# A change to a kernel

A Trainium2 kernel in Tile. Each change is traced through the code before it is run; then its result is given, and at the end why.

## The inputs

From the reference program:

~~~python
D_MODEL = 1024
BATCH = 1
SEQ = 256
DEPTH = 2
HEAD_DIM = 64
N_HEADS_MIX = 4
W_MIX = N_HEADS_MIX * HEAD_DIM
N_MIXERS = 4
QBLK = 128
ROPE_THETA = 500000.0
ROPE_DIMS = HEAD_DIM // 4
EPS = 1e-6
NEG = -1e30
BIG = 1e30
NSA_CMP_LEN = 32
NSA_CMP_STRIDE = 16
NSA_CMP_HIDDEN = 2 * HEAD_DIM
NSA_SEL_LEN = 64
NSA_TOPN = 16
NSA_WINDOW = 512
DIL_CONFIGS = ((128, 1), (512, 4), (2048, 16))
FOX_BIAS_INIT = 2.0
D_FF = 2816
N_EXPERTS = 8
TOP_K = 2
N_DENSE_LAYERS = (DEPTH + 1) // 2
N_MOE_LAYERS = DEPTH // 2
IN_SIZES = (W_MIX, 6 * HEAD_DIM, 3 * N_HEADS_MIX, 3 * W_MIX, 3 * W_MIX, 3 * W_MIX, N_HEADS_MIX, N_MIXERS * D_MODEL)
IN_COLS = sum(IN_SIZES)
POS_OFFSET_MAX = 4096
kernel_name = 'hybrid_nsa_dilated_stickbreak_fox_moe'
~~~

The reference program's inputs, by name, type and shape:

~~~text
x: float32 [1, 256, 1024]
c: float32 [1, 1024]
positions: int32 [1, 256]
w_ada: float32 [2, 1024, 6144]
b_ada: float32 [2, 6144]
norm_mix: float32 [2, 1024]
norm_ffn: float32 [2, 1024]
w_in: float32 [2, 1024, 7056]
qk_gain: float32 [2, 8, 64]
nsa_pe_k: float32 [2, 32, 64]
nsa_pe_v: float32 [2, 32, 64]
nsa_ck_w1: float32 [2, 2048, 128]
nsa_ck_w2: float32 [2, 128, 64]
nsa_cv_w1: float32 [2, 2048, 128]
nsa_cv_w2: float32 [2, 128, 64]
fox_bias: float32 [2, 4]
w_branch: float32 [2, 4, 256, 1024]
w_out: float32 [2, 1024, 1024]
ffn_w1: float32 [1, 1024, 2816]
ffn_w3: float32 [1, 1024, 2816]
ffn_w2: float32 [1, 2816, 1024]
router_w: float32 [1, 1024, 8]
moe_w1: float32 [1, 8, 1024, 2816]
moe_w3: float32 [1, 8, 1024, 2816]
moe_w2: float32 [1, 8, 2816, 1024]
~~~

## The kernel

This version passes the check below. Parts that the changes do not touch are left out, as marked.

~~~python
import math
from collections import deque
from contextlib import ExitStack
import numpy as np
import concourse.bass as bass
import concourse.tile as tile
from concourse import mybir
from concourse._compat import with_exitstack
F32 = mybir.dt.float32
F32R = mybir.dt.float32r
I32 = mybir.dt.int32
U32 = mybir.dt.uint32
# ... lines 13 to 33 left out
for _n, _w in (("aq", 256), ("akv", 384), ("ag", 12), ("b", 768), ("c", 768), ("d", 768), ("df", 4), ("mg", 4096)):
    _IN_OFF[_n] = _o
    _o += _w
def _cols():
# ... lines 38 to 48 left out
    mg = []
    for m in ORDER:
        mg += r(o["mg"] + m * D, D)
    return np.array(feat + tok + mg)
# ... lines 53 to 96 left out
class Stream:
    def __init__(self, nc, plan):
# ... lines 99 to 102 left out
        self.index = {}
        self.pieces = []
        self.first = {}
        for ci, (key, ap, split) in enumerate(plan):
            assert key not in self.index, key
            self.index[key] = ci
# ... lines 109 to 112 left out
        self.done = {}
# ... lines 114 to 120 left out
    def add_slots(self, pool, names, last=None):
        for n in names:
            self.limit[n] = len(self.plan) if last is None else self.index[last]
# ... lines 124 to 149 left out
    def ensure(self, upto):
        nc = self.nc
        while self.nsplit < min(upto, len(self.pieces)):
# ... lines 153 to 163 left out
            self.done[self.nsplit] = (wh[:, :hn], wl[:, :hn])
# ... lines 165 to 167 left out
    def presplit(self, key, n=2):
        self.ensure(self.first[self.index[key]] + n)
    def halves(self, key):
        p = self.first[self.index[key]]
        self.need(self.index[key])
        for h in range(2):
            self.ensure(p + h + 1 + self.look)
            yield self.done.pop(p + h)
    def both(self, key):
        p = self.first[self.index[key]]
        self.need(self.index[key])
        self.ensure(p + 1 + self.look)
        return self.done.pop(p), self.done.pop(p + 1)
    def raw(self, key):
        t, n, _ = self.loaded[self.index[key]]
        return t[:, :n]
    def raw_done(self, key):
        self._release(self.index[key])
# ... lines 186 to 191 left out
    def add(self, gen, first=False):
        self.threads.insert(0 if first else len(self.threads), [gen, 0.0, None])
# ... lines 194 to 250 left out
class Ring:
    def __init__(self, n):
        self.n, self.head, self.tail = n, 0, 0
        self.back = set()
    def take(self, k, ticket):
        if self.head + k - self.tail > self.n:
            return False
        ticket[0] = range(self.head, self.head + k)
        self.head += k
        return True
    def give(self, ticket):
        self.back.update(ticket[0])
        while self.tail in self.back:
            self.back.remove(self.tail)
            self.tail += 1
@with_exitstack
def trunk(ctx, tc, A):
    nc = tc.nc
    pe, dv, sc, gp, sy = nc.tensor, nc.vector, nc.scalar, nc.gpsimd, nc.sync
    ctx.enter_context(tc.manual_schedule())
    cpool = ctx.enter_context(tc.tile_pool(name="cpool", bufs=1))
    rpool = ctx.enter_context(tc.tile_pool(name="rpool", bufs=1))
    wpool = ctx.enter_context(tc.tile_pool(name="wpool", bufs=1))
    sm = ctx.enter_context(tc.tile_pool(name="sm", bufs=2))
    psx = ctx.enter_context(tc.tile_pool(name="psx", bufs=3, space=PSUM))
    psm = ctx.enter_context(tc.tile_pool(name="psm", bufs=2, space=PSUM))
    pst = ctx.enter_context(tc.tile_pool(name="pst", bufs=2, space=PSUM))
    psa = ctx.enter_context(tc.tile_pool(name="psa", bufs=1, space=PSUM))
    def bank(pool, name, tag):
        return pool.tile([P, 512], F32, name=name, tag=tag)
    px = lambda name: bank(psx, name, "x")
    pm = lambda name: bank(psm, name, "m")
    pt = lambda name: bank(pst, name, "t")
    pa = lambda name: bank(psa, name, "a")
    def acc_banks(name):
        return [px(f"{name}{b}") for b in range(3)] + [pa(f"{name}3")]
    plan = []
    def ko(w):
        return w.rearrange("(k p) n -> p k n", p=P)
    def add(key, ap, split=True):
        plan.append((key, ap, split))
    def add_item(it):
        k, l = it[0], it[1]
        if k == "ada":
            add(it, ko(A["w_ada"][l, it[3] * 256:(it[3] + 1) * 256, it[2] * D:(it[2] + 1) * D]), False)
        elif k == "in":
            add(it, A["w_in_tail"][l] if it[2] == 11 else A["w_in"][l, it[2]])
        elif k == "mg":
            add(it, A["w_in"][l, 11 + it[2]])
        elif k == "br":
            add(it, ko(A["w_branch"][l, ORDER[it[2]]]))
        elif k == "cw":
            add(it, A["nsa_ck_w1" if it[2] == 0 else "nsa_cv_w1"][l].rearrange("(j p) n -> p j n", p=P), False)
        elif k == "wo":
            add(it, ko(A["w_out"][l, it[2] * 256:(it[2] + 1) * 256]))
        elif k in ("w1", "w3"):
            add(it, A["ffn_" + k][0, it[2]])
        elif k == "w2":
            add(it, ko(A["ffn_w2"][0, it[2] * 256:(it[2] + 1) * 256]))
        elif k in ("e1", "e3"):
            add(it, A["moe_w1" if k == "e1" else "moe_w3"][0, l, it[2]])
        elif k == "e2":
            add(it, ko(A["moe_w2"][0, l, it[2] * 256:(it[2] + 1) * 256]))
    def seg(l, s):
        return [("ada", l, s, j) for j in range(4)]
    def with_lag(up, down):
        out = []
        for i, u in enumerate(up):
            out += list(u)
            if i:
                out.append(down[i - 1])
        return out + [down[-1]]
    mixf = {}
    for l in range(L):
        mg = [("mg", l, j) for j in range(16)]
        br = [("br", l, j) for j in range(4)]
        f = mg[0:6] + [br[0]] + mg[6:10] + [br[1]] + mg[10:14] + [br[2]] + mg[14:16] + [br[3]]
        if l == 0:
            for i, e in enumerate(seg(0, 2) + seg(0, 4) + seg(0, 3) + seg(0, 5)):
                f.insert(1 + 2 * i, e)
        mixf[l] = f
    ffn_items = with_lag([(("w1", 0, j), ("w3", 0, j)) for j in range(NF)], [("w2", 0, j) for j in range(NF)])
    pairs = [(e, j) for e in range(NE) for j in range(NF)]
    moe_items = with_lag([(("e1", e, j), ("e3", e, j)) for e, j in pairs], [("e2", e, j) for e, j in pairs])
    order = seg(0, 1) + seg(0, 0)
    spread = []
    for s_ in (1, 0, 2, 4, 3, 5):
# ... lines 338 to 345 stand in the diff
                order.append(it)
                if i and spread:
                    order.append(spread.pop(0))
        else:
            order += moe_items
    for it in order:
        add_item(it)
    st = Stream(nc, plan)
    NSLOT, NWH = 4, 3
    st.wtags = [(wpool, str(i)) for i in range(NWH)]
    st.look = NWH - 1
    cst = cpool.tile([P, NCST], F32, name="cst")
    cT = cpool.tile([P, KD], F32, name="cT")
    xT = cpool.tile([P, KD, S], F32, name="xT")
    bada = cpool.tile([P, L, 48], F32, name="bada")
    nrm = cpool.tile([P, 2, L, KD], F32, name="nrm")
    posi = cpool.tile([P, 2], I32, name="posi")
    pe_t = cpool.tile([P, L, 2, 16], F32, name="pe_t")
    cw2 = cpool.tile([P, L, 2, DH], F32, name="cw2")
    foxb = cpool.tile([P, L, NH], F32, name="foxb")
    sy.dma_start(cT, A["c"])
    st.add_slots(rpool, ["r0", "r1"])
    sy.dma_start(xT, A["x"])
    sy.dma_start(cst, A["cst"])
    st.add_slots(rpool, [f"r{i}" for i in range(2, NSLOT)])
    sc.dma_start(bada, A["b_ada"])
    sc.dma_start(nrm[:, 0], A["norm_mix"])
    sc.dma_start(nrm[:, 1], A["norm_ffn"])
    sc.dma_start(posi, A["positions"])
    def C(n, a=0, b=None):
        o, w = CST[n]
        return cst[:, o + a:o + (w if b is None else b)]
    ident = C("ident")
    idr = cpool.tile([P, P], F32R, name="idr")
    def rsqrt(y, t, a):
        dv.tensor_scalar(t.bitcast(I32), a.bitcast(I32), 1, None, op0=OP.logical_shift_right)
        dv.tensor_scalar(y.bitcast(I32), t.bitcast(I32), -1.0, float(0x5F3759DF), op0=OP.mult, op1=OP.add)
        for _ in range(3):
            dv.scalar_tensor_tensor(t, y, -0.5, y, op0=OP.mult, op1=OP.mult)
            dv.tensor_tensor(t, t, a, op=OP.mult)
            dv.scalar_tensor_tensor(y, t, 1.5, y, op0=OP.add, op1=OP.mult)
    def mm3(out, ah, al, bh, bl, start, stop):
        pe.matmul(out, ah, bh, start=start, stop=False)
        pe.matmul(out, ah, bl, start=False, stop=False)
        pe.matmul(out, al, bh, start=False, stop=stop)
    cact = cpool.tile([P, KD], F32, name="cact")
    sc.activation(cact, cT, AF.Tanh, scale=0.5)
    dv.scalar_tensor_tensor(cact, cact, 1.0, cT, op0=OP.add, op1=OP.mult)
    dv.tensor_scalar(cact, cact, 0.5, None, op0=OP.mult)
    for l in range(L):
        sc.dma_start(pe_t[:, l, 0], A["nsa_pe_k"][l])
        sc.dma_start(pe_t[:, l, 1], A["nsa_pe_v"][l])
        sc.dma_start(cw2[:, l, 0], A["nsa_ck_w2"][l])
        sc.dma_start(cw2[:, l, 1], A["nsa_cv_w2"][l])
        sc.dma_start(foxb[:, l], A["fox_bias"][l].partition_broadcast(P))
    mod = {}
    ada_ps = {}
    def ada_step(key):
        _, l, s, j = key
        w = st.raw(key).rearrange("p (k n) -> p k n", k=2)
        if j == 0:
            if "open" not in ada_ps:
                ada_ps["open"] = pa(f"ada{l}{s}")
                ada_ps["n"] = 0
            ada_ps[(l, s)] = (ada_ps["open"], ada_ps["n"])
            ada_ps["n"] += 1
        ps, half = ada_ps[(l, s)]
        for k in range(2):
            kk = 2 * j + k
            for g in range(4):
                pe.matmul(ps[32 * g:32 * (g + 1), half * 256:(half + 1) * 256],
                          cact[:, kk:kk + 1].to_broadcast([P, 32]), w[:, k, g * 256:(g + 1) * 256],
                          start=(kk == 0), stop=(kk == KD - 1), tile_position=(0, 32 * g))
        st.raw_done(key)
    def ada_fin(l, s):
        ps, half = ada_ps.pop((l, s))
        if "open" in ada_ps:
            ada_ps.pop("open")
# ... lines 424 to 433 left out
    def ada_thread(l, segs):
        for s in segs:
            ac = sm.tile([P, D], F32, name=f"adacc{l}{s}", tag="adacc", bufs=1)
            for j in range(4):
                key = ("ada", l, s, j)
                yield lambda: st.arrive.get(st.index[key], 1e9) <= wv.pe + 1.0 or wv.stuck
# ... lines 440 to 494 left out
        def feed(self, d):
            sq = sm.tile([P, S], F32, name=f"sq{self.tag}{d}", tag="sq")
            sc.activation(sq, xT[:, d, :], AF.Square)
            if d == 0:
                self.ps = pt(f"nps{self.tag}")
            self._sum(sq, d == 0, d == KD - 1)
        def finish(self, l, which):
            a = sm.tile([P, 2], F32, name="na", tag="na")
            y = sm.tile([P, 2], F32, name="ny", tag="ny")
            t = sm.tile([P, 2], F32, name="nt", tag="nt")
            dv.tensor_scalar(a, self.ps[:, 0:2], 1.0 / D, EPS, op0=OP.mult, op1=OP.add)
            rsqrt(y, t, a)
            rb = pt(f"nrb{self.tag}")
            for i in range(2):
                pe.matmul(rb[:, i * P:(i + 1) * P], y[:, i:i + 1].to_broadcast([P, P]), ident, start=True, stop=True)
            s = 0 if which == 0 else 3
            g1 = sm.tile([P, KD], F32, name="g1", tag="g1")
            dv.scalar_tensor_tensor(g1, mod[(l, s + 1)], 1.0, nrm[:, which, l], op0=OP.add, op1=OP.mult)
            sh = mod[(l, s)]
            def first(d):
                u = sm.tile([P, S], F32, name=f"u{self.tag}{d}", tag="nu", bufs=3)
                dv.scalar_tensor_tensor(u, xT[:, d, :], g1[:, d:d + 1], rb[:, :S], op0=OP.mult, op1=OP.mult)
                sc.activation(hh[:, d, :], u, AF.Identity, bias=sh[:, d:d + 1])
                return u
            us = [first(0)]
            for d in range(KD):
                if d + 1 < KD:
                    us.append(first(d + 1))
                dv.scalar_tensor_tensor(hl[:, d, :], us[d], sh[:, d:d + 1], hh[:, d, :].bitcast(F32),
                                        op0=OP.add, op1=OP.subtract)
    wv = Weave()
    def need(ci):
        wv.until(lambda: ci < st.nload)
        wv.pe = max(wv.pe, st.arrive[ci] - 2.6 * st.look)
    st.need = need
    st.clock = lambda: max(wv.pe, wv.dv)
    HALF = 2.62
    SPLIT_D, SPLIT_A = 1.14, 0.95
    cd = lambda n: 0.13 + 1.04e-3 * n
    ca = lambda n: 0.2 + 0.83e-3 * n
    def feat_chunk(key, ps, evac=(0, 0)):
        for h, (wh, wl) in enumerate(st.halves(key)):
            whv = wh.rearrange("p (k n) -> p k n", k=4)
            wlv = wl.rearrange("p (k n) -> p k n", k=4)
            for t in range(2):
                for k in range(4):
                    kk = h * 4 + k
                    mm3(ps[:, t * S:(t + 1) * S], whv[:, k, t * P:(t + 1) * P], wlv[:, k, t * P:(t + 1) * P],
                        hh[:, kk, :], hl[:, kk, :], start=(kk == 0 and t == 0), stop=(kk == KD - 1 and t == 1))
            if h == 0:
                wv.main(HALF, SPLIT_D, SPLIT_A)
    def tok_chunk(key, ps, n):
        for h, (wh, wl) in enumerate(st.halves(key)):
            whv = wh.rearrange("p (k n) -> p k n", k=4)
            wlv = wl.rearrange("p (k n) -> p k n", k=4)
            for i in range(2):
                for k in range(4):
                    kk = h * 4 + k
                    mm3(ps[:, i * 256:i * 256 + n], hh[:, kk, i * P:(i + 1) * P], hl[:, kk, i * P:(i + 1) * P],
                        whv[:, k, :], wlv[:, k, :], start=(kk == 0 and i == 0), stop=(kk == KD - 1 and i == 1))
            if h == 0:
                wv.main(HALF, SPLIT_D, SPLIT_A)
    def acc_chunk(key, ps4, xh, xl, first, last):
        for h, (wh, wl) in enumerate(st.halves(key)):
            for d in range(KD):
                mm3(ps4[d // 2][:, (d % 2) * S:(d % 2 + 1) * S], wh[:, d * P:(d + 1) * P], wl[:, d * P:(d + 1) * P],
                    xh[h], xl[h], start=(first and h == 0 and d % 2 == 0), stop=(last and h == 1 and d % 2 == 1))
            wv.main(HALF, SPLIT_D, SPLIT_A)
    def mixer(l, mb, mp):
        qk = mp.tile([P, 2, NQK], F32, name="qk")
        vt = mp.tile([P, 2, NV], F32, name="vt")
        gain = mp.tile([P, 8, DH], F32, name="gain")
        sc.dma_start(gain, A["qk_gain"][l].partition_broadcast(P))
        cqT = mp.tile([P, 2, S], F32, name="cqT", tag="qT0")
        ckT = mp.tile([P, 2, 2, S], F32, name="ckT", tag="kT0")
        ss = mp.tile([P, 2, 23], F32, name="ss")
        merged = mb.tile([P, KD, S], F32, name="merged")
        gate = mp.tile([P, 2, 12], F32, name="gate")
        g3 = gate.rearrange("p i (h g) -> p i h g", g=3)
# ... lines 574 to 580 stand in the diff
            a, b = c0, c0 + n
            if a < NQK:
                e = min(b, NQK)
                dv.tensor_copy(qk[:, :, a:e], v[:, :, 0:e - a])
                sq = mp.tile([P, 2, 256], F32, name="qsq", tag="t2k", bufs=2)
                sc.activation(sq[:, :, 0:e - a], v[:, :, 0:e - a], AF.Square)
                dv.reduce_sum(ss[:, :, a // DH:e // DH],
                              sq[:, :, 0:e - a].rearrange("p i (h d) -> p i h d", d=DH), axis=AX.X)
            if b > NQK:
                s0 = max(a, NQK)
                sc.activation(vt[:, :, s0 - NQK:b - NQK], v[:, :, s0 - a:b - a], AF.Copy)
        def norm_heads(h0, h1, rows):
            n = h1 - h0
            a = mp.tile([P, 2, 8], F32, name="ha", tag="ha", bufs=2)
            y = mp.tile([P, 2, 8], F32, name="hy", tag="hy", bufs=2)
            t = mp.tile([P, 2, 8], F32, name="ht", tag="ht", bufs=2)
            av, yv, tv = a[:, :, 0:n], y[:, :, 0:n], t[:, :, 0:n]
            dv.tensor_scalar(av, ss[:, :, h0:h1], 1.0 / DH, EPS, op0=OP.mult, op1=OP.add)
            rsqrt(yv, tv, av)
            yield (2.4, 0, 0)
            q = qk[:, :, h0 * DH:h1 * DH].rearrange("p i (h d) -> p i h d", d=DH)
            dv.tensor_tensor(q, q, yv[:, :, :, None].to_broadcast([P, 2, n, DH]), op=OP.mult)
            yield (cd(n * 128), 0, 0)
            for (r0, r1, gi) in rows:
                q = qk[:, :, r0 * DH:r1 * DH].rearrange("p i (h d) -> p i h d", d=DH)
                dv.tensor_tensor(q, q, gain[:, gi:gi + 1, :][:, None].to_broadcast([P, 2, r1 - r0, DH]), op=OP.mult)
                yield (cd((r1 - r0) * 128), 0, 0)
        def rope(h0, h1):
            n = h1 - h0
            v = qk[:, :, h0 * DH:h1 * DH].rearrange("p i (h d) -> p i h d", d=DH)
            x1, x2 = v[:, :, :, 0:8], v[:, :, :, 8:16]
            ts = [mp.tile([P, 2, 8, 8], F32, name=f"rp{j}", tag=f"rp{j}", bufs=1) for j in range(4)]
            t = [x[:, :, 0:n, :] for x in ts]
            cb = cos[:, :, None, :].to_broadcast([P, 2, n, 8])
            sb = sin[:, :, None, :].to_broadcast([P, 2, n, 8])
            dv.tensor_tensor(t[0], x1, cb, op=OP.mult)
            dv.tensor_tensor(t[1], x2, sb, op=OP.mult)
            dv.tensor_tensor(t[2], x2, cb, op=OP.mult)
            yield (3 * cd(16 * n), 0, 0)
            dv.tensor_tensor(t[3], x1, sb, op=OP.mult)
            dv.tensor_tensor(x1, t[0], t[1], op=OP.subtract)
            dv.tensor_tensor(x2, t[2], t[3], op=OP.add)
            yield (3 * cd(16 * n) + 0.3, 0, 0)
        def transp(name, srcs, tag):
            n = len(srcs)
            ps = pt("ps" + name)
            for j, f in enumerate(srcs):
                for i in range(2):
                    pe.transpose(ps[:, j * S + i * P:j * S + (i + 1) * P], f(i), ident)
            t = mp.tile([P, n, S], F32, name=name, tag=tag)
            sc.activation(t, ps[:, :n * S], AF.Copy)
            TP[name] = t
            return (0, ca(n * S), n * 0.43)
        def key_blocks(t, ps):
            gp.memset(t, 0.0)
            for j in range(2):
                r = slice(j * DH, (j + 1) * DH)
                sc.activation(t[r, :, j, :], ps[r, :].rearrange("p (a k) -> p a k", a=2), AF.Copy)
        def transp_k(name, srcs, tag):
            ps = pt("ps" + name)
            for j, f in enumerate(srcs):
                for i in range(2):
                    pe.transpose(ps[:, j * S + i * P:j * S + (i + 1) * P], f(i), ident)
            t = mp.tile([P, 2, 2, S], F32, name=name, tag=tag)
            key_blocks(t, ps)
            TP[name] = t
            return (0, 2 * ca(512), 0.86)
        def pair(c0):
            return lambda i: qk[:, i, c0:c0 + P]
        def dup(src, c0):
            def f(i):
                t = mp.tile([P, 2, DH], F32, name=f"dup{c0}_{i}", tag="dup", bufs=4)
                gp.tensor_copy(t, src[:, i, c0:c0 + DH][:, None, :].to_broadcast([P, 2, DH]))
                return t.rearrange("p a d -> p (a d)")
            return f
        def scores(name, q, k, kshared=None):
            tk = [None]
            yield lambda: rx.take(3, tk)
            s0 = px(name + "s0")
# ... lines 660 to 669 left out
        def softmax(name, m0, m1, gate=None, out=None):
            s0, s1, tk = cm.pop("S" + name)
            if out is None:
                kp = [None]
                yield lambda: rP.take(1, kp)
# ... lines 675 to 691 left out
            for a in range(2):
# ... lines 693 to 695 left out
                if a == 1:
                    rx.give(tk)
# ... lines 698 to 702 left out
            if gate is not None:
                s2 = su.rearrange("p (i h) -> p i h", i=2)
                dv.tensor_tensor(s2, s2, gate, op=OP.mult)
# ... lines 706 to 712 left out
        def stick(name):
            s0, s1, tk = cm.pop("S" + name)
            ku, kp = [None], [None]
            yield lambda: rP.take(1, ku)
            yield lambda: rP.take(1, kp)
            U = mp.tile([P, 1552], F32, name="U" + name, tag="Pm", bufs=2)
            Pm = mp.tile([P, 1552], F32, name="P" + name, tag="Pm", bufs=2)
            t0 = Pm[:, 0:512].rearrange("p (h k) -> p h k", h=NH)
            t1 = Pm[:, 512:1536].rearrange("p (h k) -> p h k", h=NH)
            u0 = U[:, 0:516].rearrange("p (h k) -> p h k", h=NH)
            u1 = U[:, 516:1544].rearrange("p (h k) -> p h k", h=NH)
            gp.memset(u0[:, :, P:P + 1], 1.0)
            gp.memset(u1[:, :, S:S + 1], 1.0)
            sc.activation(t0, s0.rearrange("p (h k) -> p h k", h=NH), AF.Tanh, scale=0.0625)
            yield (0, ca(512), 0)
            for a in range(2):
                sc.activation(t1[:, 2 * a:2 * a + 2, :], s1[a].rearrange("p (h k) -> p h k", h=2), AF.Tanh, scale=0.0625)
                yield (0, ca(512), 0)
            rx.give(tk)
            Mb = C("M")[:, None, :].to_broadcast([P, NH, P])
            zb = C("zero", 0, 1)
            for t, u, w in ((t0, u0, P), (t1, u1, S)):
                dv.tensor_scalar(u[:, :, 0:w], t, -0.5, 0.5, op0=OP.mult, op1=OP.add)
                dv.tensor_tensor(u[:, :, w - P:w], u[:, :, w - P:w], Mb, op=OP.max)
                yield (cd(512) + cd(4 * w) * 0.6, 0, 0)
                for h in range(NH):
                    dv.tensor_tensor_scan(u[:, h, 0:w][:, ::-1], u[:, h, 0:w][:, ::-1], zb.to_broadcast([P, w]), 1.0,
                                          op0=OP.mult, op1=OP.add)
                    if h % 2:
                        yield (2 * cd(w), 0, 0)
                for a in range(2):
                    hs = slice(2 * a, 2 * a + 2)
                    dv.tensor_tensor(t[:, hs], u[:, hs, 1:w + 1], u[:, hs, 0:w], op=OP.subtract)
                yield (2 * cd(2 * w), 0, 0)
            rP.give(ku)
            cm["P" + name] = (t0, t1, kp)
        def pT(name):
            p0, p1, kp = cm.pop("P" + name)
            kt = [None]
            yield lambda: rT.take(1, kt)
            yield "sync"
            t = mp.tile([P, 1536], F32, name="T" + name, tag="PT", bufs=2)
            for a in range(2):
                ps = pt(f"t{name}{a}")
                for b in range(2):
                    h = 2 * a + b
                    pe.transpose(ps[:, b * S:b * S + P], p0[:, h, :], ident)
                    pe.transpose(ps[:, b * S + P:b * S + S], p1[:, h, 0:P], ident)
                sc.activation(t[:, a * 512:(a + 1) * 512], ps, AF.Copy)
                yield (0, ca(512), 0.86)
            ps = pt(f"t{name}2")
            for h in range(NH):
                pe.transpose(ps[:, h * P:(h + 1) * P], p1[:, h, P:S], ident)
            sc.activation(t[:, 1024:1536], ps, AF.Copy)
            rP.give(kp)
            yield (0, ca(512), 0.86)
            cm["T" + name] = (t[:, 0:1024].rearrange("p (h q) -> p h q", h=NH),
                              t[:, 1024:1536].rearrange("p (h q) -> p h q", h=NH), kt)
        def pv(mi, name, parts, extra=None):
            ko_ = [None]
            yield lambda: rO.take(1, ko_)
            yield "sync"
            ps = pt("o" + name)
            n_mm = 0
            for p in range(2):
                for i in range(2):
                    for j in range(2):
                        h = 2 * p + j
                        out = ps[j * DH:(j + 1) * DH, p * S + i * P:p * S + (i + 1) * P]
                        ops = []
                        for (t0, t1, _), v in parts:
                            ops.append((v(0, h), t0[:, h, i * P:(i + 1) * P]))
                            if i:
                                ops.append((v(1, h), t1[:, h, :]))
                        if extra is not None:
                            ops.append(extra(h, i))
                        for n, (lh, rh) in enumerate(ops):
                            pe.matmul(out, lh, rh, start=(n == 0), stop=(n == len(ops) - 1), tile_position=(0, j * DH))
                        n_mm += len(ops)
            for (_, _, kt), _ in parts:
                rT.give(kt)
            oh = mb.tile([P, 512], F32R, name="oh" + name, tag="oh", bufs=2)
            ol = mb.tile([P, 512], F32R, name="ol" + name, tag="ol", bufs=2)
            sc.activation(oh, ps, AF.Copy)
            dv.tensor_tensor(ol, ps, oh.bitcast(F32), op=OP.subtract)
# ... lines 798 to 803 stand in the diff
            yield "sync"
# ... lines 805 to 810 stand in the diff
                v = ps[:, kv * S:(kv + 1) * S].rearrange("p (c j r) -> p c j r", c=16, j=8)
                for par in range(2):
                    r = slice(par * DH, (par + 1) * DH)
                    for jh in range(2):
                        dv.tensor_tensor(blk[r, jh * 8:jh * 8 + 8, 0:15],
                                         v[r, jh:jh + 15, :, par].rearrange("p c j -> p j c"),
                                         pe_t[r, l, kv, jh * 8:jh * 8 + 8][:, :, None].to_broadcast([DH, 8, 15]),
                                         op=OP.add)
                cm[("blk", kv)] = blk
            yield (8 * 0.3, 0, 0.86)
        def compress_hidden(kv):
            w = st.raw(("cw", l, kv)).rearrange("p (j n) -> p j n", j=16)
            blk = cm[("blk", kv)]
            ps = pt(f"ch{kv}")
            for r in range(4):
                for g in range(4):
                    j = 4 * r + g
                    pe.matmul(ps[32 * g:32 * (g + 1), 0:P], blk[:, j, :], w[:, j, :], start=(r == 0), stop=(r == 3),
                              tile_position=(0, 32 * g))
            st.raw_done(("cw", l, kv))
            t = mp.tile([P, P], F32, name=f"chs{kv}", tag="chs", bufs=2)
            dv.tensor_copy(t, ps[:, 0:P])
            cm[("hid", kv)] = t
            return (cd(128), 0, 0.9)
        def compress_out():
            ps = pt("ch2")
            for kv in range(2):
                pe.matmul(ps[:, kv * 32:(kv + 1) * 32], cm[("hid", kv)], C("sel"), start=True, stop=True)
            x = mp.tile([P, 64], F32, name="gx", tag="gx", bufs=1)
            y = mp.tile([P, 64], F32, name="gy", tag="gy", bufs=1)
            dv.tensor_copy(x, ps[:, 0:64])
            dv.tensor_tensor(y, x, x, op=OP.mult)
            dv.tensor_scalar(y, y, 0.044715, 1.0, op0=OP.mult, op1=OP.add)
            dv.tensor_tensor(y, y, x, op=OP.mult)
            yield (1.0, 0, 0.45)
            sc.activation(y, y, AF.Tanh, scale=math.sqrt(2 / math.pi))
            yield (0, 0.3, 0)
            dv.scalar_tensor_tensor(y, y, 1.0, x, op0=OP.add, op1=OP.mult)
            gb = mp.tile([P, 6, 32], F32, name="gb")
            dv.tensor_scalar(gb[:, 0, :], y[:, 0:32], 0.5, None, op0=OP.mult)
            dv.tensor_scalar(gb[:, 2:6, :], y[:, 32:64][:, None, :].to_broadcast([P, 4, 32]), 0.5, None, op0=OP.mult)
            w2d = mp.tile([P, 2, DH], F32, name="w2d")
            gp.tensor_copy(w2d, cw2[:, l, 0][:, None, :].to_broadcast([P, 2, DH]))
            yield (0.8, 0, 0)
            yield "sync"
            ps = pt("ckv")
            pe.matmul(ps[:, 0:32], w2d.rearrange("p a d -> p (a d)"), gb[:, 0, :], start=True, stop=True)
            pe.matmul(ps[:, 64:128], gb[:, 2:6, :].rearrange("p a c -> p (a c)"), cw2[:, l, 1], start=True, stop=True)
            kc = mp.tile([P, 2, 32], F32, name="ckc")
            vc = mp.tile([P, NH, DH], F32, name="cvc")
            gp.memset(kc, 0.0)
            gp.memset(vc, 0.0)
            for j in range(2):
                sc.activation(kc[j * DH:(j + 1) * DH, j, :], ps[j * DH:(j + 1) * DH, 0:32], AF.Copy)
            for h in range(NH):
                sc.activation(vc[32 * h:32 * (h + 1), h, :], ps[32 * h:32 * (h + 1), 64:128], AF.Copy)
            cm["kc"], cm["vc"] = kc, vc
            yield (0, 6 * 0.25, 0.45)
        def cmp_attn():
            kc, q = cm["kc"], TP["anr"]
            tk = [None]
            yield lambda: rx.take(1, tk)
            yield "sync"
            ps = px("cs")
            for i in range(2):
                for p in range(2):
                    o = (i * 4 + 2 * p) * 32
                    pe.matmul(ps[:, o:o + 64], q[:, p, i * P:(i + 1) * P], kc, start=True, stop=True)
            pc = mp.tile([P, 2, NH, 32], F32, name="pc")
            for i in range(2):
                dv.scalar_tensor_tensor(pc[:, i], ps[:, i * P:(i + 1) * P].rearrange("p (h k) -> p h k", h=NH), 0.125,
                                        C("cmask", i * 32, i * 32 + 32)[:, None, :].to_broadcast([P, NH, 32]),
                                        op0=OP.mult, op1=OP.add)
            rx.give(tk)
            mx = mp.tile([P, 8], F32, name="cmx", tag="cmx", bufs=2)
            su = mp.tile([P, 8], F32, name="csu", tag="csu", bufs=2)
            f = pc.rearrange("p i h k -> p (i h) k")
            dv.tensor_reduce(mx, f, axis=AX.X, op=OP.max)
            dv.tensor_tensor(f, f, mx[:, :, None].to_broadcast([P, 8, 32]), op=OP.subtract)
# ... lines 890 to 909 left out
        def fox():
# ... lines 911 to 916 left out
            sc.activation(y, y, AF.Exp, scale=-1.0)
            sc.activation(y, y, AF.Ln, bias=1.0)
            yield (0, 3.2, 0)
            dv.tensor_scalar(x, x, 0.0, None, op0=OP.min)
            dv.tensor_tensor(lf, y, x, op=OP.subtract)
            yield (0.4, 0, 0)
            kp = [None]
            yield lambda: rP.take(1, kp)
            yield "sync"
            FBt = mp.tile([P, 1552], F32, name="FB", tag="Pm", bufs=2)
            FB = FBt[:, 0:1536].rearrange("p (h k) -> p h k", h=NH)
            for a in range(2):
                ps = pt(f"fb{a}")
                for b in range(2):
                    h = 2 * a + b
                    o = b * S
                    pe.matmul(ps[:, o:o + P], lf[:, 0, h:h + 1].to_broadcast([P, P]), C("U"), start=True, stop=True)
                    pe.matmul(ps[:, o + P:o + S], lf[:, 0, h:h + 1].to_broadcast([P, P]), C("ones"), start=True,
                              stop=False)
                    pe.matmul(ps[:, o + P:o + S], lf[:, 1, h:h + 1].to_broadcast([P, P]), C("U"), start=False, stop=True)
                v = ps.rearrange("p (b k) -> p b k", b=2)
                Cb = C("C")[:, None, :].to_broadcast([P, 2, P])
                f = FB[:, 2 * a:2 * a + 2, :]
                dv.tensor_tensor(f[:, :, 0:P], v[:, :, 0:P], Cb, op=OP.add)
                sc.activation(f[:, :, P:S], v[:, :, 0:P], AF.Copy)
                dv.tensor_tensor(f[:, :, S:384], v[:, :, P:S], Cb, op=OP.add)
                yield (2 * cd(256), ca(256), 1.3)
            cm["FB"] = (FB, kp)
        def caus0():
            return C("C")[:, None, :].to_broadcast([P, NH, P])
        def caus1(a):
            o = CST["zero"][0]
            return cst[:, o:o + S][:, None, :].to_broadcast([P, 2, S])
        def vv(c0, shared=False):
            return lambda kt, h: vt[:, kt, c0 + (0 if shared else h * DH):c0 + (0 if shared else h * DH) + DH]
        def unit_c():
            yield has("ck")
            yield "sync"
            yield from scores("c", cqT, ckT)
            rq0.give(cm["rq0c"])
            yield from stick("c")
            yield from pT("c")
            yield has("in10")
            yield from pv(0, "c", [(cm["Tc"], vv(V_C))])
        def unit_b():
            yield has("in3")
            yield from norm_heads(0, 8, [(0, 4, 4), (4, 8, 5)])
            yield from rope(0, 8)
            tk = [None]
            yield lambda: rq1.take(1, tk)
            yield "sync"
            yield transp("bq", [pair(C_BQ), pair(C_BQ + P)], "qT1")
            yield transp_k("bk", [pair(C_BK), pair(C_BK + P)], "kT1")
            yield "sync"
            yield from scores("b", TP["bq"], TP["bk"])
            rq1.give(tk)
            yield from softmax("b", C("ln0")[:, None, :].to_broadcast([P, NH, P]),
                               lambda a: C("ln1")[:, None, :].to_broadcast([P, 2, S]))
            yield from pT("b")
            yield has("in9")
            yield from pv(1, "b", [(cm["Tb"], vv(V_B))])
        def unit_d():
            yield has("in7")
            yield from norm_heads(15, 23, [(15, 19, 6), (19, 23, 7)])
            tk = [None]
            yield lambda: rq0.take(1, tk)
            yield "sync"
            yield transp("dq", [pair(C_DQ), pair(C_DQ + P)], "qT0")
            yield transp_k("dk", [pair(C_DK), pair(C_DK + P)], "kT0")
            yield has("in11")
            yield from fox()
            yield "sync"
            yield from scores("d", TP["dq"], TP["dk"])
            rq0.give(tk)
            FB, kp = cm["FB"]
            yield from softmax("d", FB[:, :, 0:P], lambda a: FB[:, 2 * a:2 * a + 2, P:384], out=(FB, kp))
            yield from pT("d")
            yield from pv(2, "d", [(cm["Td"], vv(V_D))])
# ... lines 995 to 1011 stand in the diff
            yield (0.3, 0.3, 0)
            done.add("gate")
            yield "sync"
            yield from scores("s", TP["ar"], TP["kk"], 0)
            yield from softmax("s", caus0(), caus1, g3[:, :, :, 1])
            yield "sync"
            yield from scores("w", TP["ar"], TP["kk"], 1)
            rq1.give(tk)
            yield from pT("s")
            yield from softmax("w", caus0(), caus1, g3[:, :, :, 2])
            yield from pT("w")
# ... lines 1023 to 1030 stand in the diff
            yield compress_hidden(0)
# ... lines 1032 to 1044 stand in the diff
        ps = pm("pcq")
        feat_chunk(("in", l, 0), ps)
        sc.activation(cqT, ps, AF.Copy)
        wv.main(HALF, SPLIT_D, SPLIT_A + ca(512))
        ps = pm("pck")
        feat_chunk(("in", l, 1), ps)
        key_blocks(ckT, ps)
        done.add("ck")
        wv.main(HALF, SPLIT_D, SPLIT_A + 2 * ca(512))
        for j in range(10):
            c0 = j * 256
            n = min(256, NTOK - c0)
            ps = pm(f"pt{j}")
            tok_chunk(("in", l, 2 + j), ps, n)
            evac_tok(ps, c0, n)
            done.add(f"in{2 + j}")
            wv.main(HALF, SPLIT_D + (2 * cd(512) if c0 < NQK else 0), SPLIT_A + ca(512))
        for it in mixf[l]:
            if it[0] == "ada":
                wv.pump()
            elif it[0] == "mg":
                ps = pm(f"mg{it[2]}")
                feat_chunk(it, ps)
                g = mp.tile([P, 512], F32, name=f"G{it[2]}", tag="G", bufs=6)
                sc.activation(g, ps, AF.Tanh, scale=0.5)
                G[it[2]] = g
                wv.main(HALF, SPLIT_D, SPLIT_A + ca(512))
            else:
                mi = it[2]
                wv.until(lambda: mi in oT)
                oh, ol, kt = oT.pop(mi)
                w01 = st.both(it)
                for b in range(4):
                    ps = pm(f"br{mi}{b}")
                    for t in range(2):
                        d = 2 * b + t
                        for h in range(2):
                            mm3(ps[:, t * S:(t + 1) * S], w01[h][0][:, d * P:(d + 1) * P],
                                w01[h][1][:, d * P:(d + 1) * P], oh[:, h * S:(h + 1) * S], ol[:, h * S:(h + 1) * S],
                                start=(t == 0 and h == 0), stop=(t == 1 and h == 1))
                    g = G.pop(mi * 4 + b)
                    mv = merged[:, 2 * b:2 * b + 2, :].rearrange("p a t -> p (a t)")
                    if mi == 0:
                        dv.scalar_tensor_tensor(mv, g, 1.0, ps, op0=OP.add, op1=OP.mult)
                    else:
                        t2 = mp.tile([P, 512], F32, name="brt", tag="t2k", bufs=2)
                        dv.scalar_tensor_tensor(t2, g, 1.0, ps, op0=OP.add, op1=OP.mult)
                        gp.tensor_tensor(mv, mv, t2, op=OP.add)
                    if b == 3:
                        rO.give(kt)
                    wv.main(1.31, SPLIT_D / 2 + cd(512) + 0.4, SPLIT_A / 2)
        return merged
    def out_proj(l, mb, merged, norm_next):
        banks = acc_banks(f"wo{l}")
        for j in range(4):
            mh = mb.tile([P, 512], F32R, name=f"mh{j}", tag="oh", bufs=2)
            ml = mb.tile([P, 512], F32R, name=f"ml{j}", tag="ol", bufs=2)
            mv = merged[:, 2 * j:2 * j + 2, :].rearrange("p a t -> p (a t)")
            sc.activation(mh, mv, AF.Copy, scale=0.5)
            dv.scalar_tensor_tensor(ml, mv, 0.5, mh.bitcast(F32), op0=OP.mult, op1=OP.subtract)
            acc_chunk(("wo", l, j), banks, [mh[:, 0:S], mh[:, S:512]], [ml[:, 0:S], ml[:, S:512]], j == 0, j == 3)
        residual(banks, mod[(l, 2)], norm_next)
    def residual(banks, g, norm_next):
        for d in range(KD):
            dv.scalar_tensor_tensor(xT[:, d, :], banks[d // 2][:, (d % 2) * S:(d % 2 + 1) * S], g[:, d:d + 1],
                                    xT[:, d, :], op0=OP.mult, op1=OP.add)
            norm_next.feed(d)
    def ffn(fp, norm_next):
        banks = acc_banks("f2")
        acts = {}
        wv.dv = wv.ac = wv.pe
        wv.add(ada_thread(1, (1, 0, 2, 4, 3, 5)), True)
        st.add_slots(fp, [f"f{i}" for i in range(8)], ("w2", 0, NF - 1))
        def up(j):
            pA = pm(f"fa{j}")
            feat_chunk(("w1", 0, j), pA)
            s = fp.tile([P, 512], F32, name=f"fs{j}", tag="fs", bufs=2)
            sc.activation(s, pA, AF.Silu)
            wv.main(HALF, SPLIT_D, SPLIT_A + ca(512))
# ... lines 1124 to 1143 left out
    def moe(fp):
# ... lines 1145 to 1273 left out
        def flip_act(e, j):
            a = acts.pop((e, j))
            p2 = pt(f"at{e}_{j}")
# ... lines 1277 to 1385 left out
    for l in range(L):
        nf = Norm(f"f{l}")
        first = ("w1", 0, 0) if l == 0 else ("e1", 0, 0)
        with ExitStack() as bc:
            mb = bc.enter_context(tc.tile_pool(name=f"mixb{l}", bufs=1))
            with ExitStack() as mc:
                mp = mc.enter_context(tc.tile_pool(name=f"mix{l}", bufs=1))
# ... lines 1393 to 1460 left out
~~~

## The check

Each version is built for the chip and then run in the instruction-level simulator with its race detector on. The run must end, and the outputs must be finite and agree with the reference within bounds. A version can fail by a data race, a semaphore race, a deadlock, NaN or inf, wrong values, a read of memory that it has not written, or a refusal by the build. The simulator fills memory that was never written with NaN and refuses most reads of bytes that still belong to an earlier tile. Tile gives a tile its slot at its first write; tiles of one tag take their slots in the order in which the code first writes them, while other ready work may be reordered; a deadlock over slots is found when the kernel is built.

## Change 1, to the kernel above

~~~diff
--- before.py
+++ after.py
@@ -338,8 +338,7 @@
         spread += seg(1, s_)
     for l in range(L):
         f = list(mixf[l])
-        at = f.index(("mg", l, 5))
-        f[at:at] = [("cw", l, 0), ("cw", l, 1)]
+        f[1:1] = [("cw", l, 0), ("cw", l, 1)]
         order += [("in", l, j) for j in range(12)] + f + [("wo", l, j) for j in range(4)]
         if l == 0:
             for i, it in enumerate(ffn_items):
@@ -574,7 +573,7 @@
         G, oT, TP, cm = {}, {}, {}, {}
         done = set()
         has = lambda *ks: (lambda: all(k in done for k in ks))
-        rx, rP, rT, rO = Ring(3), Ring(2), Ring(2), Ring(2)
+        rx, rP, rT, rO, rD = Ring(3), Ring(2), Ring(2), Ring(2), Ring(4)
         rq0, rq1 = Ring(1), Ring(1)
         def evac_tok(ps, c0, n):
             v = ps.rearrange("p (i n) -> p i n", i=2)
@@ -798,6 +797,8 @@
             oT[mi] = (oh, ol, ko_)
             yield (cd(512), ca(512), n_mm * 0.11)
         def compress_in():
+            td = [None]
+            yield lambda: rD.take(4, td)
             dk, dvv = dup(qk, C_KC), dup(vt, V_VC)
             ins = [dk(0), dk(1), dvv(0), dvv(1)]
             yield (1.0, 0, 0)
@@ -805,6 +806,7 @@
             ps = pt("cin")
             for i in range(4):
                 pe.transpose(ps[:, i * P:(i + 1) * P], ins[i], ident)
+            rD.give(td)
             for kv in range(2):
                 blk = mp.tile([P, 16, 32], F32, name=f"blk{kv}")
                 gp.memset(blk, 0.0)
@@ -995,17 +997,21 @@
         def unit_a():
             yield has("in5")
             yield from norm_heads(8, 15, [(8, 12, 0), (12, 13, 2), (13, 14, 3), (14, 15, 1)])
+            done.add("kc")
             yield "sync"
             yield transp("anr", [pair(C_AQ), pair(C_AQ + P)], "anr")
             yield from rope(8, 14)
             dks, dkw = dup(qk, C_KS), dup(qk, C_KW)
             tk = [None]
             yield lambda: rq1.take(1, tk)
+            td = [None]
+            yield lambda: rD.take(4, td)
             ks = [dks(0), dks(1), dkw(0), dkw(1)]
             yield (1.0, 0, 0)
             yield "sync"
             yield transp("ar", [pair(C_AQ), pair(C_AQ + P)], "qT1")
             yield transp_k("kk", [lambda i: ks[i], lambda i: ks[2 + i]], "kT1")
+            rD.give(td)
             yield has("in11")
             sc.activation(gate, vt[:, :, V_AG:V_AG + 12], AF.Tanh, scale=0.5)
             dv.tensor_scalar(gate, gate, 0.5, 0.5, op0=OP.mult, op1=OP.add)
@@ -1023,8 +1029,7 @@
             yield lambda: "pcT" in cm
             yield from pv(3, "a", [(cm["Ts"], vv(V_VS, True)), (cm["Tw"], vv(V_VW, True))], cmp_extra)
         def unit_cmp():
-            yield has("in7", "gate")
-            yield lambda: "anr" in TP
+            yield has("in7", "kc")
             yield from compress_in()
             yield lambda: st.arrive.get(st.index[("cw", l, 1)], 1e9) <= wv.pe or wv.stuck
             yield "sync"
@@ -1032,13 +1037,15 @@
             yield compress_hidden(1)
             yield "sync"
             yield from compress_out()
+            yield lambda: "anr" in TP
+            yield has("gate")
             yield "sync"
             yield from cmp_attn()
         tk0 = [None]
         rq0.take(1, tk0)
         cm["rq0c"] = tk0
         wv.dv = wv.ac = wv.pe
-        for u in (unit_c, unit_b, unit_d, unit_a, unit_cmp):
+        for u in (unit_cmp, unit_c, unit_b, unit_d, unit_a):
             wv.add(u())
         if l == 0:
             wv.add(ada_thread(0, (2, 4, 3, 5)), True)
~~~

### Trace

1. Hunks in order.
 - Plan: `("cw", l, 0)` and `("cw", l, 1)` move from before `("mg", l, 5)` to index 1 of `f`.
 - `rD = Ring(4)` is added, a counter at trace time only.
 - `compress_in` takes 4 from `rD` before its four `dup` tiles (tag "dup", bufs=4) and gives them back after the four transposes.
 - `unit_a` adds `done.add("kc")` after `norm_heads`, and takes and gives `rD` around its four dups.
 - `unit_cmp` starts on `has("in7", "kc")`; its waits on "anr" and "gate" move to just before `cmp_attn`.
 - `unit_cmp` becomes the first thread of the five.
 No shape, tile, bank or operand is new.

2. Plan positions. For l=0, `mixf` is mg0, ada, mg1, ada, mg2 and so on; after the splice it is mg0, cw0, cw1, ada, mg1, ada, mg2. The main loop walks `mixf[l]`, and `f = list(mixf[l])` is a copy, so the loop never meets a cw item. Each key still goes into the plan once, so `assert key not in self.index` holds.

3. Is key head 14 final when `compress_in` copies it? The last row of `norm_heads(8, 15, ...)` is `(14, 15, 1)`, and it is traced before `yield from` returns. `done.add("kc")` comes after that. `rope(8, 14)` covers heads 8 to 13 only, so head 14 is not rotated afterwards. The kernel needs this unrotated but normalized head, the one gained by row 1. That C_KC names head 14 lies in lines left out, but the rope bound and the row order fit it: 12 and 13 are the rotated ks and kw. The copy reads the same values as before.

4. Is `vt[:, i, V_VC:V_VC+64]` written by then? The old gate included "gate", which implies in11, so this hunk removes real cover. NQK is 23*64 = 1472. For "in7" the chunk is j=5, c0=1280, n=256, b=1536. `evac_tok` writes qk 1280..1472 and vt 0..64, then `done.add("in7")` follows. So in7 covers V_VC only if V_VC is 0. Lines 53 to 96, which fix it, are left out. The printed gates give indirect evidence. in9 ends at column 2048, vt 576, and V_B is read after it. in10 ends at vt 832, and V_C is read after it. A layout with three 64-wide a-values, then b, c and d puts V_B at 192..448 and V_C at 448..704, and both gates agree. The old `has("in7", "gate")` named in7 although "gate" already implied it, and head 14 ends at column 960, inside in5. So in7 was named for the value half, which fits V_VC=0. An order with vc third among the a-values would not be covered; this stays the main uncertainty.

5. The dup tiles. Two groups of four share four slots. Could both groups be traced before the first is read? `take` refuses when `self.head + k - self.tail > self.n`. With 4 held, 4+4-0 > 4 refuses; after `give`, tail is 4 and 4+4-4 = 4 passes. In `compress_in` the give follows all four `pe.transpose(..., ins[i], ident)`. In `unit_a` it follows `transp_k`, whose transposes read ks[0..3]. The bq and anr transposes use `pair`, not dups. Whichever group goes second waits in Tile for PE reads traced earlier, and those reads wait on gpsimd copies traced earlier still, so there is no cycle.

6. Lock order. `unit_a` takes `rq1` first, then `rD`. `compress_in` holds `rD` across a cost yield and a "sync", and asks for no other ring. `unit_a` holds `rD` across cost yields and syncs only; `has("in11")` comes after the give. Neither holder of `rD` waits for a ring the other holds.

7. Can cmp be starved of "kc" while the stream waits for cw slots? cw0 and cw1 hold two of the four slots until `st.raw_done` in `compress_hidden`. Reaching that call needs in7, kc, `rD` and arrival. "kc" needs in5 and a `norm_heads` that takes no ring. The old path needed "gate", hence in11 and `rq1`, which unit_b held through its scores. The new prerequisites are a subset, and all of them precede cw in the plan. With cw0, cw1, ada0 and mg1 in the slots, splitting mg1 frees one for ada1, and ada0 or cw frees the next for mg2. Progress does not depend on a later load.

8. Could `or wv.stuck` let `st.raw(("cw", l, 0))` run before the load? cmp may now park at this gate as early as in7, when cw is five to six plan items ahead. During in8..in11 only split items occupy slots, and these are released by the main path's own splits; the layer 0 ada items after cw are not loaded yet. So the need() conditions there should hold without a stuck state. By `need(mg1)` the in-order load has passed both cw items. Weave and the release code are left out, so this rests on the visible structure.

9. Other shared storage that cmp reaches earlier. The "t" banks have bufs=2: "cin", "ch0", "ch1", "ch2" and "ckv" are each written and fully read between two yields, so no cmp bank stays live over another thread. `chs` has bufs=2 for two tiles. gx and gy are used once per layer. blk0, blk1, gb, w2d, ckc and cvc have their own tags. cw2 and pe_t are loaded at the start.

10. The end of cmp. `cmp_attn` evaluates `cm["kc"], TP["anr"]` on entry, after both moved waits. The string "kc" in `done` is a different container from `cm["kc"]`, which `compress_out` sets. gate is complete before the left-out lines use it. `rx.take(1, tk)` against scores' take of 3 is exclusive: 1+3 > 3. cmp now comes ahead of unit_a in priority, so "pcT" becomes available no later relative to the holders of `rT`.

11. PSUM accumulation. `compress_hidden` writes four quadrants at `tile_position=(0, 32*g)`, each start and stop pair in its own quadrant and tile. The Trainium skill (PSUM page) treats groups in different quadrants as independent. Being issued earlier alters nothing, since no other group has that bank while it runs.

12. The order of b, d and a among themselves is unchanged, so the single-buffer rp0..rp3 and the two-buffer ha, hy, ht keep their relative priority; cmp uses none of them. The exact interleaving depends on Weave lines not shown.

13. Weighing. No printed line gives a fault. The riskiest new access is the copy of `vt` at V_VC right after in7. It is closed by `evac_tok` writing vt 0..64 before `done.add("in7")`, given V_VC=0. The next risk is a forced stuck gate before cw is loaded. If either failed, the result would be a read of unwritten data or a build stop. The forecast is a pass.

Verdict before the run: it passes the check (chance of passing: 82 in 100).

### Result

The version passed the check.

## Why change 1 passed

A near version deadlocked:

~~~text
DeadlockException: Deadlock detected!
Tile dup896_0_2368 (needed by I-2369, InstTensorCopy from kernel.py::652) is waiting for a slot of tag 'dup' of pool 'mix0' (bufs=4); all of that tag's slots are held by dup768_0_2279, dup768_1_2281, dup832_0_2283, dup832_1_2285.
Tile raw53_2462 (needed by I-2463, InstDMACopy from kernel.py::141) is waiting for a slot of tag 'r3' of pool 'rpool' (bufs=1); all of that tag's slots are held by raw52_2435.
If the tiles on a line above must be live at the same time, raise bufs= for their tag or give some of them another tag.
  line 1457, in kernel: with tile.TileContext(nc) as tc:
~~~

From that version to this one:

~~~diff
--- before.py
+++ after.py
@@ -574,5 +574,5 @@
         done = set()
         has = lambda *ks: (lambda: all(k in done for k in ks))
-        rx, rP, rT, rO = Ring(3), Ring(2), Ring(2), Ring(2)
+        rx, rP, rT, rO, rD = Ring(3), Ring(2), Ring(2), Ring(2), Ring(4)
         rq0, rq1 = Ring(1), Ring(1)
         def evac_tok(ps, c0, n):
@@ -798,4 +798,6 @@
             yield (cd(512), ca(512), n_mm * 0.11)
         def compress_in():
+            td = [None]
+            yield lambda: rD.take(4, td)
             dk, dvv = dup(qk, C_KC), dup(vt, V_VC)
             ins = [dk(0), dk(1), dvv(0), dvv(1)]
@@ -805,4 +807,5 @@
             for i in range(4):
                 pe.transpose(ps[:, i * P:(i + 1) * P], ins[i], ident)
+            rD.give(td)
             for kv in range(2):
                 blk = mp.tile([P, 16, 32], F32, name=f"blk{kv}")
@@ -1002,4 +1005,6 @@
             tk = [None]
             yield lambda: rq1.take(1, tk)
+            td = [None]
+            yield lambda: rD.take(4, td)
             ks = [dks(0), dks(1), dkw(0), dkw(1)]
             yield (1.0, 0, 0)
@@ -1007,4 +1012,5 @@
             yield transp("ar", [pair(C_AQ), pair(C_AQ + P)], "qT1")
             yield transp_k("kk", [lambda i: ks[i], lambda i: ks[2 + i]], "kT1")
+            rD.give(td)
             yield has("in11")
             sc.activation(gate, vt[:, :, V_AG:V_AG + 12], AF.Tanh, scale=0.5)
~~~

The weak place is tag "dup" with bufs=4. `unit_a` needs `ks = [dks(0), dks(1), dkw(0), dkw(1)]` and `compress_in` needs `ins = [dk(0), dk(1), dvv(0), dvv(1)]`. Each group is copied before a cost yield and `yield "sync"`, and transposed only afterwards.

The near version lacked `rD`. Its message shows `dup896_0_2368` waiting while `dup768_0`, `dup768_1`, `dup832_0` and `dup832_1` hold all four slots. These are `unit_a`'s ks and kw copies, so `compress_in` had entered between their writes and `transp_k`. Likely the "cin" transposes then stood ahead of the kk transposes on the in-order PE stream. They needed the new dups, whose slots only the kk transposes could free. The message does not print that PE pair. The `raw53` wait on `r3` is likely a consequence.

Here `yield lambda: rD.take(4, td)` refuses a second group, since 4+4-0 > 4, until `rD.give(td)`, which follows the four "cin" transposes or `transp_k`. Every reader of the first group is therefore traced before the second group's first copy. The rule (four slots, freed by their readers) comes from the message and the code.

The earlier start is also covered: `done.add("kc")` follows the gain on head 14, and the waits on "anr" and "gate" still precede `cmp_attn`.

On a chip. No chip run of this version is shown, and a pass in the simulator leaves that open.

The trace in hindsight. The forecast was right. Step 5 decided it: the counts 4+4-0 and 4+4-4 and the places of both gives are correct, and step 6 closes the lock order.

One claim in step 7 is false: "The new prerequisites are a subset". `rD` is new, and `unit_a` may hold it. That wait is bounded, because `unit_a` gives it before `has("in11")`, as step 6 states.

Step 8's "During in8..in11 only split items occupy slots" does not hold up either. With four slots loaded in plan order, the slots once in11 is split would be those of mg0, cw0, cw1 and the first ada item, so the cw items are likely loaded already during in11. The release code is left out, so this is inferred. It makes an early cw read less likely, not more.

Step 4 inferred V_VC=0 from left-out lines, and step 8 rested on unseen Weave and release code. Step 10's claim about "pcT" and step 12 also lean on unseen code. The pass settles for this build and run that no unwritten value was read and no early cw read failed; it does not prove V_VC=0.

To carry over. When a thread is moved earlier and shares a tag with another thread that yields between writing and reading its tiles, count both groups against bufs. Then check that a reservation spans from before the first copy to after the last reader is traced.
